# First block narrowed to one key tile, zero fills of the key and value caches dropped, and the opening's weight loads and packing reordered

A Trainium2 kernel in raw Bass, reviewed for correctness before it was run.

## The reference

~~~python
import math
import jax, jax.numpy as jnp
from jax import lax
import numpy as np
D_MODEL = 1024
BATCH = 1
SEQ = 1024
DEPTH = 1
MEM_LEN = 256
EPS = 1e-6
NEG = -1e30
MAX_POS_OFFSET = 4096
MLA_HEADS = 4
MLA_NOPE = 64
MLA_ROPE = 32
MLA_V = 64
MLA_Q_RANK = 192
MLA_KV_RANK = 128
MLA_OUT = MLA_HEADS * MLA_V
ROPE_THETA = 10000.0
LRU_WIDTH = 512
LRU_BLOCKS = 8
LRU_BLOCK = LRU_WIDTH // LRU_BLOCKS
CONV_W = 4
LRU_C = 8.0
DIFF_HEADS = 4
DIFF_DK = 32
DIFF_DV = 2 * DIFF_DK
DIFF_QK = DIFF_HEADS * 2 * DIFF_DK
DIFF_OUT = DIFF_HEADS * DIFF_DV
MIX_WIDTH = MLA_OUT + LRU_WIDTH + DIFF_OUT
IN_SPLITS = (
    MLA_Q_RANK,
    MLA_Q_RANK + MLA_KV_RANK,
    MLA_Q_RANK + MLA_KV_RANK + MLA_ROPE,
    MLA_Q_RANK + MLA_KV_RANK + MLA_ROPE + LRU_WIDTH,
    MLA_Q_RANK + MLA_KV_RANK + MLA_ROPE + 2 * LRU_WIDTH,
    MLA_Q_RANK + MLA_KV_RANK + MLA_ROPE + 2 * LRU_WIDTH + DIFF_QK,
    MLA_Q_RANK + MLA_KV_RANK + MLA_ROPE + 2 * LRU_WIDTH + 2 * DIFF_QK,
)
IN_WIDTH = MLA_Q_RANK + MLA_KV_RANK + MLA_ROPE + 2 * LRU_WIDTH + 2 * DIFF_QK + DIFF_OUT
N_BUCKETS = 32
MAX_DIST = 128
CROSS_HEADS = 4
CROSS_DH = D_MODEL // CROSS_HEADS
PEER_HEADS = 8
PEER_NKEYS = 128
PEER_EXPERTS = PEER_NKEYS * PEER_NKEYS
PEER_TOPK = 16
PEER_DQ = 128
Q_BLOCK = 128
TOKEN_BLOCK = 128
kernel_name = 'hybrid_mla_rglru_diffattn_peer'
def rmsnorm(x, g):
    x32 = x.astype(jnp.float32)
    y = x32 * lax.rsqrt(jnp.mean(x32 * x32, axis=-1, keepdims=True) + EPS)
    return (y * g.astype(jnp.float32)).astype(x.dtype)
def rope(x, pos):
    r = x.shape[-1]
    inv = ROPE_THETA ** (-jnp.arange(0, r, 2, dtype=jnp.float32) / r)
    ang = pos.astype(jnp.float32)[..., None] * inv
    if x.ndim == 4:
        ang = ang[:, :, None, :]
    cos, sin = jnp.cos(ang), jnp.sin(ang)
    x32 = x.astype(jnp.float32)
    x1, x2 = x32[..., : r // 2], x32[..., r // 2:]
    return jnp.concatenate([x1 * cos - x2 * sin, x1 * sin + x2 * cos], axis=-1).astype(x.dtype)
def t5_bucket(rel):
    n = jnp.maximum(-rel, 0)
    max_exact = N_BUCKETS // 2
    large = max_exact + (jnp.log(jnp.maximum(n, 1).astype(jnp.float32) / max_exact)
                         / math.log(MAX_DIST / max_exact) * (N_BUCKETS - max_exact)).astype(jnp.int32)
    large = jnp.minimum(large, N_BUCKETS - 1)
    return jnp.where(n < max_exact, n, large)
def causal_depthwise_conv(x, w, b):
    s = x.shape[1]
    xp = jnp.pad(x, ((0, 0), (CONV_W - 1, 0), (0, 0)))
    y = b
    for k in range(CONV_W):
        y = y + xp[:, k:k + s] * w[k]
    return y
def _linear_combine(c1, c2):
    a1, b1 = c1
    a2, b2 = c2
    return a1 * a2, a2 * b1 + b2
def rg_lru_branch(x_in, gate_in, conv_w, conv_b, w_a, b_a, w_x, b_x, lam):
    b, s, _ = x_in.shape
    xc = causal_depthwise_conv(x_in, conv_w, conv_b)
    xb = xc.reshape(b, s, LRU_BLOCKS, LRU_BLOCK)
    r = jax.nn.sigmoid(jnp.einsum('bsgi,gij->bsgj', xb, w_a) + b_a).reshape(b, s, LRU_WIDTH)
    i = jax.nn.sigmoid(jnp.einsum('bsgi,gij->bsgj', xb, w_x) + b_x).reshape(b, s, LRU_WIDTH)
    log_a = -LRU_C * r.astype(jnp.float32) * jax.nn.softplus(-lam.astype(jnp.float32))
    a = jnp.exp(log_a)
    u = jnp.sqrt(-jnp.expm1(2.0 * log_a)) * (i * xc).astype(jnp.float32)
    _, h = lax.associative_scan(_linear_combine, (a, u), axis=1)
    return h.astype(x_in.dtype) * jax.nn.gelu(gate_in, approximate=False)
def causal_block_attention(q_nope, q_rope, k_nope, k_rope, v_mla, q_d, k_d, v_d, positions, rel_bias, lam):
    b, s = positions.shape
    n_blocks = s // Q_BLOCK
    k_idx = jnp.arange(s)
    mla_scale = 1.0 / math.sqrt(MLA_NOPE + MLA_ROPE)
    diff_scale = 1.0 / math.sqrt(DIFF_DK)
    def one_block(blk):
        start = blk * Q_BLOCK
        sl = lambda t: lax.dynamic_slice_in_dim(t, start, Q_BLOCK, axis=1)
        q_idx = start + jnp.arange(Q_BLOCK)
        mask = k_idx[None, :] <= q_idx[:, None]
        s1 = (jnp.einsum('bqhd,bkhd->bhqk', sl(q_nope), k_nope)
              + jnp.einsum('bqhr,bkr->bhqk', sl(q_rope), k_rope)).astype(jnp.float32) * mla_scale
        p1 = jax.nn.softmax(jnp.where(mask, s1, NEG), axis=-1).astype(v_mla.dtype)
        o_mla = jnp.einsum('bhqk,bkhd->bqhd', p1, v_mla)
        rel = positions[:, None, :] - sl(positions)[:, :, None]
        bias = jnp.moveaxis(rel_bias[t5_bucket(rel)], -1, 1).astype(jnp.float32)
        s2 = jnp.einsum('bqhcd,bkhcd->bhcqk', sl(q_d), k_d).astype(jnp.float32) * diff_scale + bias[:, :, None]
        p2 = jax.nn.softmax(jnp.where(mask, s2, NEG), axis=-1)
        w = (p2[:, :, 0] - lam * p2[:, :, 1]).astype(v_d.dtype)
        o_diff = jnp.einsum('bhqk,bkhd->bqhd', w, v_d)
        return o_mla, o_diff
    o_mla, o_diff = lax.map(one_block, jnp.arange(n_blocks))
    o_mla = jnp.moveaxis(o_mla, 0, 1).reshape(b, s, MLA_HEADS, MLA_V)
    o_diff = jnp.moveaxis(o_diff, 0, 1).reshape(b, s, DIFF_HEADS, DIFF_DV)
    return o_mla, o_diff
def hybrid_mixer(h, positions, rel_bias, layer_idx, w_in, q_norm, w_uq, kv_norm, w_ukv,
                 conv_w, conv_b, w_a, b_a, w_x, b_x, lru_lambda, diff_lambda, diff_norm,
                 out_norm_mla, out_norm_lru, w_out):
    b, s, _ = h.shape
    c_q, c_kv, k_r, x_lru, g_lru, q_d, k_d, v_d = jnp.split(h @ w_in, IN_SPLITS, axis=-1)
    q = (rmsnorm(c_q, q_norm) @ w_uq).reshape(b, s, MLA_HEADS, MLA_NOPE + MLA_ROPE)
    q_nope, q_rope = q[..., :MLA_NOPE], rope(q[..., MLA_NOPE:], positions)
    kv = (rmsnorm(c_kv, kv_norm) @ w_ukv).reshape(b, s, MLA_HEADS, MLA_NOPE + MLA_V)
    k_nope, v_mla = kv[..., :MLA_NOPE], kv[..., MLA_NOPE:]
    k_rope = rope(k_r, positions)
    q_d = q_d.reshape(b, s, DIFF_HEADS, 2, DIFF_DK)
    k_d = k_d.reshape(b, s, DIFF_HEADS, 2, DIFF_DK)
    v_d = v_d.reshape(b, s, DIFF_HEADS, DIFF_DV)
    lam_init = 0.8 - 0.6 * math.exp(-0.3 * layer_idx)
    dl = diff_lambda.astype(jnp.float32)
    lam = jnp.exp(jnp.sum(dl[0] * dl[1])) - jnp.exp(jnp.sum(dl[2] * dl[3])) + lam_init
    o_mla, o_diff = causal_block_attention(q_nope, q_rope, k_nope, k_rope, v_mla,
                                           q_d, k_d, v_d, positions, rel_bias, lam)
    o_diff = (rmsnorm(o_diff, diff_norm) * (1.0 - lam_init)).reshape(b, s, DIFF_OUT)
    o_mla = rmsnorm(o_mla.reshape(b, s, MLA_OUT), out_norm_mla)
    o_lru = rmsnorm(rg_lru_branch(x_lru, g_lru, conv_w, conv_b, w_a, b_a, w_x, b_x, lru_lambda), out_norm_lru)
    y = jnp.concatenate([o_mla, o_lru, o_diff], axis=-1)
    return y @ w_out
def memory_cross_attention(h, mem_n, w_cq, w_ckv, w_co):
    b, s, d = h.shape
    m = mem_n.shape[1]
    q = (h @ w_cq).reshape(b, s, CROSS_HEADS, CROSS_DH)
    k, v = jnp.split(mem_n @ w_ckv, 2, axis=-1)
    k = k.reshape(b, m, CROSS_HEADS, CROSS_DH)
    v = v.reshape(b, m, CROSS_HEADS, CROSS_DH)
    sc = jnp.einsum('bshd,bmhd->bhsm', q, k).astype(jnp.float32) * (1.0 / math.sqrt(CROSS_DH))
    p = jax.nn.softmax(sc, axis=-1).astype(v.dtype)
    o = jnp.einsum('bhsm,bmhd->bshd', p, v).reshape(b, s, d)
    return o @ w_co
def peer_ffn(h, w_q, keys, u, v):
    b, s, d = h.shape
    q = (h @ w_q).reshape(b, s, PEER_HEADS, 2, PEER_DQ // 2)
    sc = jnp.einsum('bshcd,cnd->bshcn', q, keys).astype(jnp.float32)
    top_s, top_i = lax.top_k(sc, PEER_TOPK)
    cand = top_s[..., 0, :, None] + top_s[..., 1, None, :]
    best_s, best_c = lax.top_k(cand.reshape(b, s, PEER_HEADS, PEER_TOPK * PEER_TOPK), PEER_TOPK)
    ia = best_c // PEER_TOPK
    ib = best_c % PEER_TOPK
    experts = (jnp.take_along_axis(top_i[..., 0, :], ia, axis=-1) * PEER_NKEYS
               + jnp.take_along_axis(top_i[..., 1, :], ib, axis=-1))
    g = jax.nn.softmax(best_s, axis=-1).astype(h.dtype)
    n_blk = (b * s) // TOKEN_BLOCK
    hb = h.reshape(n_blk, TOKEN_BLOCK, d)
    eb = experts.reshape(n_blk, TOKEN_BLOCK, PEER_HEADS, PEER_TOPK)
    gb = g.reshape(n_blk, TOKEN_BLOCK, PEER_HEADS, PEER_TOPK)
    def block(args):
        xt, et, gt = args
        act = jax.nn.gelu(jnp.einsum('td,thkd->thk', xt, u[et]), approximate=False)
        return jnp.einsum('thk,thkd->td', gt * act, v[et])
    y = lax.map(block, (hb, eb, gb))
    return y.reshape(b, s, d)
def setup_inputs(seed: int = 0) -> dict:
    key = jax.random.key(seed)
    ks = jax.random.split(key, 40)
    f32 = jnp.float32
    L, D = DEPTH, D_MODEL
    def nrm(i, shape, scale):
        return jax.random.normal(ks[i], shape, f32) * scale
    def gain(i, shape):
        return 1.0 + 0.02 * jax.random.normal(ks[i], shape, f32)
    x = nrm(0, (BATCH, SEQ, D), 1.0)
    mem = nrm(1, (BATCH, MEM_LEN, D), 1.0)
    offset = jax.random.randint(ks[2], (BATCH, 1), 0, MAX_POS_OFFSET, dtype=jnp.int32)
    positions = offset + jnp.arange(SEQ, dtype=jnp.int32)[None, :]
    rel_bias = nrm(3, (N_BUCKETS, DIFF_HEADS), 0.2)
    norm_mix = gain(4, (L, D))
    w_in = nrm(5, (L, D, IN_WIDTH), D ** -0.5)
    mla_q_norm = gain(6, (L, MLA_Q_RANK))
    mla_w_uq = nrm(7, (L, MLA_Q_RANK, MLA_HEADS * (MLA_NOPE + MLA_ROPE)), MLA_Q_RANK ** -0.5)
    mla_kv_norm = gain(8, (L, MLA_KV_RANK))
    mla_w_ukv = nrm(9, (L, MLA_KV_RANK, MLA_HEADS * (MLA_NOPE + MLA_V)), MLA_KV_RANK ** -0.5)
    lru_conv_w = nrm(10, (L, CONV_W, LRU_WIDTH), CONV_W ** -0.5)
    lru_conv_b = nrm(11, (L, LRU_WIDTH), 0.01)
    lru_w_a = nrm(12, (L, LRU_BLOCKS, LRU_BLOCK, LRU_BLOCK), LRU_BLOCK ** -0.5)
    lru_b_a = nrm(13, (L, LRU_BLOCKS, LRU_BLOCK), 0.01)
    lru_w_x = nrm(14, (L, LRU_BLOCKS, LRU_BLOCK, LRU_BLOCK), LRU_BLOCK ** -0.5)
    lru_b_x = nrm(15, (L, LRU_BLOCKS, LRU_BLOCK), 0.01)
    a_pow = jax.random.uniform(ks[16], (L, LRU_WIDTH), f32, 0.9, 0.999)
    a0 = a_pow ** (1.0 / LRU_C)
    lru_lambda = jnp.log(a0) - jnp.log1p(-a0)
    diff_lambda = nrm(17, (L, 4, DIFF_DK), 0.1)
    diff_norm = gain(18, (L, DIFF_DV))
    out_norm_mla = gain(19, (L, MLA_OUT))
    out_norm_lru = gain(20, (L, LRU_WIDTH))
    w_out = nrm(21, (L, MIX_WIDTH, D), MIX_WIDTH ** -0.5)
    norm_cross = gain(22, (L, D))
    norm_mem = gain(23, (L, D))
    w_cq = nrm(24, (L, D, D), D ** -0.5)
    w_ckv = nrm(25, (L, D, 2 * D), D ** -0.5)
    w_co = nrm(26, (L, D, D), D ** -0.5)
    norm_ffn = gain(27, (L, D))
    peer_w_q = nrm(28, (L, D, PEER_HEADS * PEER_DQ), D ** -0.5)
    peer_keys = nrm(29, (L, 2, PEER_NKEYS, PEER_DQ // 2), (PEER_DQ // 2) ** -0.5)
    peer_u = nrm(30, (L, PEER_EXPERTS, D), D ** -0.5)
    peer_v = nrm(31, (L, PEER_EXPERTS, D), PEER_HEADS ** -0.5)
    norm_final = gain(32, (D,))
    return {'x': x, 'mem': mem, 'positions': positions, 'rel_bias': rel_bias,
            'norm_mix': norm_mix, 'w_in': w_in,
            'mla_q_norm': mla_q_norm, 'mla_w_uq': mla_w_uq, 'mla_kv_norm': mla_kv_norm, 'mla_w_ukv': mla_w_ukv,
            'lru_conv_w': lru_conv_w, 'lru_conv_b': lru_conv_b, 'lru_w_a': lru_w_a, 'lru_b_a': lru_b_a,
            'lru_w_x': lru_w_x, 'lru_b_x': lru_b_x, 'lru_lambda': lru_lambda,
            'diff_lambda': diff_lambda, 'diff_norm': diff_norm,
            'out_norm_mla': out_norm_mla, 'out_norm_lru': out_norm_lru, 'w_out': w_out,
            'norm_cross': norm_cross, 'norm_mem': norm_mem, 'w_cq': w_cq, 'w_ckv': w_ckv, 'w_co': w_co,
            'norm_ffn': norm_ffn, 'peer_w_q': peer_w_q, 'peer_keys': peer_keys,
            'peer_u': peer_u, 'peer_v': peer_v, 'norm_final': norm_final}
def reference(x, mem, positions, rel_bias, norm_mix, w_in, mla_q_norm, mla_w_uq, mla_kv_norm, mla_w_ukv,
              lru_conv_w, lru_conv_b, lru_w_a, lru_b_a, lru_w_x, lru_b_x, lru_lambda,
              diff_lambda, diff_norm, out_norm_mla, out_norm_lru, w_out,
              norm_cross, norm_mem, w_cq, w_ckv, w_co,
              norm_ffn, peer_w_q, peer_keys, peer_u, peer_v, norm_final):
    for l in range(DEPTH):
        h = rmsnorm(x, norm_mix[l])
        x = x + hybrid_mixer(h, positions, rel_bias, l, w_in[l], mla_q_norm[l], mla_w_uq[l],
                             mla_kv_norm[l], mla_w_ukv[l], lru_conv_w[l], lru_conv_b[l],
                             lru_w_a[l], lru_b_a[l], lru_w_x[l], lru_b_x[l], lru_lambda[l],
                             diff_lambda[l], diff_norm[l], out_norm_mla[l], out_norm_lru[l], w_out[l])
        h = rmsnorm(x, norm_cross[l])
        x = x + memory_cross_attention(h, rmsnorm(mem, norm_mem[l]), w_cq[l], w_ckv[l], w_co[l])
        h = rmsnorm(x, norm_ffn[l])
        x = x + peer_ffn(h, peer_w_q[l], peer_keys[l], peer_u[l], peer_v[l])
    return rmsnorm(x, norm_final)
_drawn_inputs = setup_inputs
def setup_inputs(seed=0):
    import zlib
    import numpy as np
    out = dict(_drawn_inputs(seed))
    spreads = {}
    factors = {'mla_q_norm': 4.084,
     'mla_kv_norm': 2.921,
     'lru_b_a': 8.0,
     'lru_b_x': 8.0,
     'diff_lambda': 8.0,
     'diff_norm': 4.633,
     'out_norm_mla': 4.093,
     'out_norm_lru': 3.354,
     'norm_cross': 8.0,
     'norm_mem': 7.977,
     'norm_ffn': 24.568,
     'norm_final': 7.491}
    for name, (base, spread) in spreads.items():
        noise = np.random.default_rng([zlib.crc32(name.encode()), seed]).standard_normal(out[name].shape)
        drawn = base * np.exp(spread * noise) if base else spread * noise
        out[name] = __import__('jax').numpy.asarray(drawn.astype(out[name].dtype))
    for name, factor in factors.items():
        out[name] = (out[name] * factor).astype(out[name].dtype)
    return out
~~~

## The kernel before

This version passed the check below.

Parts that the change does not touch are left out, as marked.

~~~python
import math
from contextlib import ExitStack
import concourse.bass as bass
import numpy as np
from concourse import mybir
F32 = mybir.dt.float32
I32 = mybir.dt.int32
U32 = mybir.dt.uint32
ALU = mybir.AluOpType
ACT = mybir.ActivationFunctionType
AX_X = mybir.AxisListType.X
P = 128
D = 1024
KT = D // P
SEQ = 1024
NB = SEQ // P
MEM = 256
MT = MEM // P
EPS = 1e-6
NEG = -1e30
MLA_H, NOPE, ROPE, MLA_V = 4, 64, 32, 64
Q_RANK, KV_RANK = 192, 128
MLA_SCALE = 1.0 / math.sqrt(NOPE + ROPE)
ROPE_THETA = 10000.0
LRU_W, LRU_G, CONV_W = 512, 64, 4
LT = LRU_W // P
DIFF_H, DK, DV = 4, 32, 64
DIFF_SCALE = 1.0 / math.sqrt(DK)
LAM_INIT = 0.8 - 0.6 * math.exp(-0.3 * 0)
CROSS_H = 4
CROSS_SCALE = 1.0 / math.sqrt(D // CROSS_H)
BUCKETS, MAX_DIST = 32, 128
HEADS, NKEYS, TOPK = 8, 128, 16
EXPERTS = HEADS * TOPK
HALF = 512
W_RING = 4
U_RING = 9
V_RING = 9
STEP = 8
STEPS = EXPERTS // STEP
IN_TILES = 17
MEM_SLICES = 4 * KT
BLOCK_SLICES = 2 * (IN_TILES + 4 * KT)
IN_SLICES = 2 * IN_TILES
CURVE = 2 * SEQ
PITCH = CURVE + P
_COLS = [("mix", KT), ("cross", KT), ("mem", KT), ("ffn", KT), ("qn", 2), ("kvn", 1), ("yn", KT), ("conv_w", CONV_W * LT),
         ("conv_b", LT), ("gate_b", 2 * LT), ("lam", LT), ("freq", 1), ("sign", 1)]
COL, N_COLS = {}, 0
# ... lines 50 to 58 left out
TWO_PI_A = 6.28125
TWO_PI_B = float(np.float32(np.round((2 * math.pi - TWO_PI_A) * 2 ** 21) / 2 ** 21))
TWO_PI_C = 2 * math.pi - TWO_PI_A - TWO_PI_B
ROUND = 1.5 * 2.0 ** 23
PIECES = [("norm_mix", 1.5), ("project_0", 3.9), ("project_1", 5.9), ("project_2", 4.2), ("latents", 0.9),
# ... lines 64 to 69 left out
FIRST_STAGES = ["norm_mix"] + [f"project_{g}" for g in range(5)]
NEXT_STAGES = ["next_square", "next_norm"] + [f"next_{g}" for g in range(5)]
FRONT_END = EXPERTS
# ... lines 73 to 84 left out
TENSOR_STOPS = [
# ... lines 86 to 133 left out
VECTOR_STOPS = [
# ... lines 135 to 183 left out
SCALAR_STOPS = [
    {"latents": (1, 7), "mla_up": (10,), "gates": (14, 18, 20), "mla_0": (28, 30), "mla_1": (30, 30), "mla_2": (32, 32),
     "mla_3": (32, 34), "diff_0": (34, 38, 42), "diff_1": (42, 42, 42), "diff_2": (47, 47, 48), "diff_3": (48, 51, 53),
     "norm_cross": (59,), "cross_q": (59, 60, 67), "cross_scores": (71,), "cross_mix": (73, 73, 74), "norm_ffn": (82,),
     "peer_q": (82, 84, 88), "next_square": (90,), "peer_scores": (90,), "next_0": (104, 109), "next_1": (114, 114),
     "next_2": (117, 120), "next_4": (125, 125), "choose_1": (125, 125)},
    {"latents": (1, 7), "mla_up": (10,), "gates": (14, 18, 20), "mla_0": (28, 30), "mla_1": (30, 30), "mla_2": (32, 32),
     "mla_3": (32, 34), "diff_0": (34, 38, 42), "diff_1": (42, 42, 42), "diff_2": (47, 47, 48), "diff_3": (48, 51, 53),
     "norm_cross": (59,), "cross_q": (59, 60, 67), "cross_scores": (71,), "cross_mix": (73, 73, 74), "norm_ffn": (82,),
     "peer_q": (82, 84, 88), "next_square": (90,), "peer_scores": (90,), "next_0": (104, 109), "next_1": (114, 114),
     "next_2": (117, 120), "next_4": (125, 125), "choose_1": (125, 125)},
    {"latents": (1, 7), "mla_up": (10,), "gates": (14, 18, 20), "mla_0": (28, 30), "mla_1": (30, 30), "mla_2": (32, 32),
     "mla_3": (32, 34), "diff_0": (34, 38, 42), "diff_1": (42, 42, 42), "diff_2": (47, 47, 48), "diff_3": (48, 51, 53),
     "norm_cross": (59,), "cross_q": (59, 60, 67), "cross_scores": (71,), "cross_mix": (73, 73, 74), "norm_ffn": (82,),
     "peer_q": (82, 84, 88), "next_square": (90,), "peer_scores": (90,), "next_0": (104, 109), "next_1": (114, 114),
     "next_2": (117, 120), "next_4": (125, 125), "choose_1": (125, 125)},
    {"latents": (1, 7), "mla_up": (10,), "gates": (14, 18, 20), "mla_0": (28, 30), "mla_1": (30, 30), "mla_2": (32, 32),
     "mla_3": (32, 34), "diff_0": (34, 38, 42), "diff_1": (42, 42, 42), "diff_2": (47, 47, 48), "diff_3": (48, 51, 53),
     "norm_cross": (59,), "cross_q": (59, 60, 67), "cross_scores": (71,), "cross_mix": (73, 73, 74), "norm_ffn": (82,),
     "peer_q": (82, 84, 88), "next_square": (90,), "peer_scores": (90,), "next_0": (104, 109), "next_1": (114, 114),
     "next_2": (117, 120), "next_4": (125, 125), "choose_1": (125, 125)},
    {"latents": (1, 7), "mla_up": (10,), "gates": (14, 18, 20), "mla_0": (28, 30), "mla_1": (30, 30), "mla_2": (32, 32),
     "mla_3": (32, 34), "diff_0": (34, 38, 42), "diff_1": (42, 42, 42), "diff_2": (47, 47, 48), "diff_3": (48, 51, 53),
     "norm_cross": (59,), "cross_q": (59, 60, 67), "cross_scores": (71,), "cross_mix": (73, 73, 74), "norm_ffn": (82,),
     "peer_q": (82, 84, 88), "next_square": (90,), "peer_scores": (90,), "next_0": (104, 109), "next_1": (114, 114),
     "next_2": (117, 120), "next_4": (125, 125), "choose_1": (125, 125)},
    {"latents": (1, 7), "mla_up": (10,), "gates": (14, 18, 20), "mla_0": (28, 30), "mla_1": (30, 30), "mla_2": (32, 32),
     "mla_3": (32, 34), "diff_0": (34, 38, 42), "diff_1": (42, 42, 42), "diff_2": (47, 47, 48), "diff_3": (48, 51, 53),
     "norm_cross": (59,), "cross_q": (59, 60, 67), "cross_scores": (71,), "cross_mix": (73, 73, 74), "norm_ffn": (82,),
     "peer_q": (82, 84, 88), "next_square": (90,), "peer_scores": (90,), "next_0": (104, 109), "next_1": (114, 114),
     "next_2": (117, 120), "next_4": (125, 125), "choose_1": (125, 125)},
    {"latents": (1, 7), "mla_up": (10,), "gates": (14, 18, 20), "mla_0": (28, 30), "mla_1": (30, 30), "mla_2": (32, 32),
     "mla_3": (32, 34), "diff_0": (34, 38, 42), "diff_1": (42, 42, 42), "diff_2": (47, 47, 48), "diff_3": (48, 51, 53),
     "norm_cross": (59,), "cross_q": (59, 60, 67), "cross_scores": (71,), "cross_mix": (73, 73, 74), "norm_ffn": (82,),
     "peer_q": (82, 84, 88), "peer_scores": (90,), "choose_1": (125, 125)},
]
CROSS_PACKS = 12
MEM_AT = [24] * 4 + [26] * 4 + [28] * 3 + [29] * 2 + list(range(31, 45)) + [51, 54, 57, 59, 59]
def pieces(p):
    return [i for i, at in enumerate(MEM_AT) if at == p]
LOOPS = [(1, 2, 2), (2, 3, 3), (3, 4, 4), (4, 5, 5), (5, 6, 6), (6, 7, 7), (7, 8, 8)]
GATE_LAG = 1
DIAG_LAG = STEP + 2
SUM_LAG = STEP + 5
GATHER_LAG = STEP + 4
SHARE = 8
TAIL = EXPERTS - 24
SUM_SLOTS = 7
ADD_SLOTS = 1
FIRST = EXPERTS // 2
NEAR = 4
PAIRS = NEAR * TOPK + (TOPK - NEAR) * NEAR
OUT_STEPS = 9
SUM_AT, SQUARE_AT, SCALE_AT, STORE_AT, HAND_AT = SUM_LAG, SUM_LAG + 1, SUM_LAG + 1, SUM_LAG + 3, SUM_LAG + 5
END = EXPERTS + SUM_LAG
def program(nc, x, wstream, columns, w_uq, w_ukv, w_gates, keys_t, ffn_gain, final_gain, mem, positions, pos_cols,
            rel_bias, diff_lambda, peer_u, peer_v, out):
    with ExitStack() as ctx:
        def sb(name, shape, dt=F32):
            return ctx.enter_context(nc.sbuf_tensor(name, shape, dt))
        def pb(name, cols):
            return ctx.enter_context(nc.psum_tensor(name, [P, cols], F32))
        def sem(name):
            return ctx.enter_context(nc.semaphore(name))
        rows = sb("rows", [P, U_RING + V_RING, D])
        u_rows, v_rows = rows[:, 0:U_RING, :], rows[:, U_RING:U_RING + V_RING, :]
        w_ring = sb("w_ring", [P, W_RING, 2 * HALF])
        ident = sb("ident", [P, P])
        ones = sb("ones", [P, P])
# ... lines 253 to 336 left out
        bias_d = nc.dram_tensor("bias_rows", (DIFF_H + 1, (SEQ + P) * PITCH), F32, kind="Internal").ap()
        bias_rows = bias_d.rearrange("h (r c) -> h r c", c=PITCH)
        slanted = bias_d[:, 1:1 + P * (PITCH + 1)].rearrange("h (p c) -> h p c", c=PITCH + 1)
        packed = nc.dram_tensor("packed", (BLOCK_SLICES // 2, P, 2 * HALF), F32, kind="Internal").ap()
        rope_d = nc.dram_tensor("rope_rows", (2, ROPE, SEQ), F32, kind="Internal").ap()
# ... lines 342 to 416 left out
        class Pace:
# ... lines 418 to 423 left out
            def to(self, r):
                if self.bp is not None:
                    for p in range(self.at, r):
                        self.position(self.bp, p)
                elif self.opening is not None:
                    for p in range(self.at, r):
                        self.opening(p)
                self.at = max(self.at, r)
            def part(self, share):
                self.to(int(self.first + share * (self.last - self.first)) if self.bp is None else next(self.ahead))
            def run(self, front, b):
                for name, self.first, self.last in spans():
# ... lines 436 to 445 left out
        def stages(front, last=False):
            return {n: f for n, f in front.items() if n not in FIRST_STAGES and not (last and n in NEXT_STAGES)}
        def row_of(bp, p, lag):
            j = p - lag
            if j >= 0:
                return (bp, j) if j < EXPERTS else (bp, None)
            return (bp, None) if isinstance(bp, int) and bp == 0 else (bp - 1, j + EXPERTS)
        def row_slot(b, j, ring):
            return (b * EXPERTS + j) % ring
        def row_landings(b, j, ring):
            return 16 * ((b * EXPERTS + j) // ring + 1)
        def ends_block(bp, p, at):
            return p == at and not (isinstance(bp, int) and bp == 0)
        wide = [NB]
        def key_tiles(b):
            return 2 if isinstance(b, int) and b == 0 else wide[0]
        def turn_groups(b):
            n = key_tiles(b)
            half = (n + 1) // 2 if n <= 4 else 4
            return [(0, half, ps_p[1][:, :]), (half, n, ps_s[:, HALF:] if n <= 4 else ps_p[1][:, :])]
        def wait_more(eng, semaphore, waited, n):
            eng.wait_ge(semaphore, eng.snap(waited) + n)
            eng.reg_add(waited, waited, n)
        block = ctx.enter_context(nc.Block())
        @block.sync
        def _(sp):
            def load_pair(i, n):
                ge(sp, w_used, n - 2 * W_RING + 2)
                dst = w_ring[:, slot_of(n), :]
                if n < MEM_SLICES + BLOCK_SLICES:
                    dst, src = dst.rearrange("p (s c) -> p s c", s=2), wstream[i:i + 2].rearrange("s p c -> p s c")
                else:
                    src = packed[(i - MEM_SLICES) // 2]
                sp.dma_start(dst, src).then_inc(w_landed[slot_of(n)], 16)
            def pack(first, last):
                for i in range(first, last):
                    src = wstream[MEM_SLICES + 2 * i:MEM_SLICES + 2 * i + 2].rearrange("s p c -> p s c")
                    sp.dma_start(packed[i].rearrange("p (s c) -> p s c", s=2), src)\
                      .then_inc(first_packed if i < IN_TILES else rest_packed, 16)
            sp.dma_start(cols[:, :], columns).then_inc(cols_in, 16)
            sp.dma_start(x_in[:, :], x[0:P, :]).then_inc(x_landed, 16)
            sp.dma_start(table[:, :], rel_bias.partition_broadcast(P)).then_inc(rows_in, 16)
            sp.dma_start(g_cur[:, 0:4 * DK], diff_lambda.partition_broadcast(P)).then_inc(rows_in, 16)
            for i in range(0, 2 * W_RING, 2):
                load_pair(MEM_SLICES + i, i)
            for t in range(MT):
                sp.dma_start(mem_x[t][:, :], mem[t * P:(t + 1) * P, :]).then_inc(mem_in, 16)
# ... lines 493 to 515 left out
            def store_rows():
# ... lines 517 to 531 left out
                sp.nop()
            def front_loads(b, c0, c1):
                for i in range(c0, c1, 2):
                    if b or i >= 2 * W_RING:
# ... lines 536 to 561 left out
            w_at = {"project_0": (0, 3), "project_1": (3, 7), "project_2": (7, 11), "project_3": (11, 15),
                    "project_4": (15, 17), "mix_out": (17, 25), "cross_q": (25, 33), "cross_out": (33, 41),
                    "peer_q": (41, 49)}
            ahead_slices = 2 * W_RING
            front = {n: (lambda b, r=r: front_loads(b, per_tile * r[0], per_tile * r[1])) for n, r in w_at.items()}
            for g in range(5):
                front[f"next_{g}"] = lambda b, g=g: front[f"project_{g}"](b + 1)
            def cross_q(b):
                load_x(b + 1)
                front_loads(b, per_tile * 25, per_tile * 33)
            def project_3(b):
                front_loads(b, per_tile * 11, per_tile * 15)
                if isinstance(b, int) and b == 0:
                    store_rope()
                load_rope(b)
            def project_4(b):
                front_loads(b, per_tile * 15, per_tile * 17)
                if isinstance(b, int) and b == 0:
                    for i in range(0, 2 * W_RING, 2):
                        load_pair(i, IN_SLICES + i)
                    store_curves()
                    store_rows()
                    load_bias(b, DIFF_H)
                    load_bias(b, 0)
                    return
                load_bias(b, DIFF_H)
                front_loads(b, per_tile * 17, per_tile * 17 + ahead_slices)
            def opening(p):
                for i in pieces(p):
                    if i % 2 == 0:
                        continue
                    pack(i - 1, i + 1)
                    i += 2 * W_RING - 1
                    if i < MEM_SLICES:
                        load_pair(i, IN_SLICES + i)
                    else:
                        front_loads(0, IN_SLICES + (i - MEM_SLICES), IN_SLICES + (i - MEM_SLICES) + 2)
            def mix_out(b):
                front_loads(b, per_tile * 17 + ahead_slices, per_tile * 25)
            front["project_3"], front["project_4"], front["mix_out"], front["cross_q"] = project_3, project_4, mix_out, cross_q
            for h in range(1, DIFF_H):
                front[f"diff_{h - 1}"] = lambda b, h=h: load_bias(b, h)
            mask_tiles = [2]
            def first_next(b):
                sp.wait_ge(first_packed, 16 * IN_TILES)
                front_loads(1, 0, per_tile * 3)
            pace = Pace(None, opening)
            pace.run(front | {"cross_scores": lambda b: pack(MEM_SLICES, MEM_SLICES + CROSS_PACKS),
                              "top_0": lambda b: pack(MEM_SLICES + CROSS_PACKS, BLOCK_SLICES // 2), "next_0": first_next}, 0)
            pace = Pace(None)
            front["latents"] = lambda b: load_bias(b, 0)
            sp.wait_ge(rest_packed, 16 * (BLOCK_SLICES // 2 - IN_TILES))
            for first, last, wide[0] in LOOPS:
                mask_tiles[0] = max(n for f, _, n in LOOPS if f <= last)
                if first == NB - 1:
                    front["cross_q"] = lambda b: front_loads(b, per_tile * 25, per_tile * 33)
                with sp.Fori(first, last) as b:
                    pace.run(stages(front, last=first == NB - 1), b)
            sp.wait_ge(fin_stored, 16 * NB)
        @block.gpsimd
        def _(pool):
            pool.memset(ident[:, :], 0.0).then_inc(pool_step, 1)
            pool.iota(away_i.bitcast(I32), [[0, 1]], base=P - 1, channel_multiplier=-1).then_inc(consts_made, 1)
            pool.iota(iota_i[:, :], [[1, TOPK]], base=0, channel_multiplier=0).then_inc(consts_made, 1)
            pool.wait_ge(pool_step, 1)
            pool.affine_select(out=ident[:, :], in_=ident[:, :], compare_op=ALU.not_equal, fill=1.0, base=0,
                               pattern=[[-1, P]], channel_multiplier=1).then_inc(consts_made, 1)
            pool.iota(counted.bitcast(I32), [[1, BUCKETS // 2 + 1]], base=0, channel_multiplier=0).then_inc(consts_made, 1)
            for k, start in enumerate(bucket_starts() + [3.0e38]):
                if k >= BUCKETS // 2:
                    pool.memset(limits[:, k + 1:k + 2], start).then_inc(pre["limits"], 1)
            pool.memset(conv_in[:, :, 0:CONV_W - 1], 0.0).then_inc(cleared, 1)
            pool.memset(h_last[:, :], 0.0).then_inc(cleared, 1)
            pool.wait_ge(pre["flag"], 1)
            for t in (k_mla[:, :, P:], k_diff[:, :, P:], v_mla[:, 1:, :], v_diff[:, 1:, :]):
                pool.memset(t, 0.0).then_inc(cleared, 1)
            pool.memset(curve[DIFF_H][:, 0:SEQ], 0.0).then_inc(pre["blank"], 1)
            for h in range(DIFF_H, -1, -1):
                pool.memset(curve[h][:, SEQ:CURVE], NEG).then_inc(pre["blank"], 1)
            waited = dict.fromkeys((u_used, ids_handed, v_ids_handed), 0)
            def wait_next(semaphore):
                waited[semaphore] += 1
                pool.wait_ge(semaphore, waited[semaphore])
            def gather_u(b, j):
                wait_next(u_used)
                slot = row_slot(b, j, U_RING)
                pool.indirect_dma_start(u_rows[:, slot, :], None, peer_u,
                                        bass.IndirectOffsetOnAxis(ap=ids_u[:, j:j + 1], axis=0)).then_inc(u_landed[slot], 16)
            def gather_v(b, j):
                slot = row_slot(b, j, V_RING)
                before = b * EXPERTS + j - V_RING
                if before >= 0:
                    held, row = before // EXPERTS, before % EXPERTS
                    if on_vector(held, row):
                        pool.wait_ge(v_added, ADD_SLOTS + adds_before(held, row) + 1)
                    else:
                        pool.wait_ge(v_used, SUM_SLOTS + sums_before(held, row) + 1)
                ids = ids_u if j < FIRST else ids_v
                pool.indirect_dma_start(v_rows[:, slot, :], None, peer_v,
                                        bass.IndirectOffsetOnAxis(ap=ids[:, j:j + 1], axis=0)).then_inc(v_landed[slot], 16)
            def retrieve(b, more):
# ... lines 663 to 669 left out
                for k in range(GATHER_LAG):
                    if more and k == 0:
                        wait_next(ids_handed)
                    if more:
# ... lines 674 to 740 left out
        def _(pe):
# ... lines 742 to 760 left out
            def mem_piece(i):
# ... lines 762 to 770 left out
                else:
                    n, kt = divmod(i - 2 * KT, KT)
                    if kt == 0:
                        pe.wait_ge(pre["k_out"], 4 if n else 2)
                    w = mem_slice(i)
                    for t in range(MT):
# ... lines 777 to 871 left out
                    for i in range(LT):
                        ins = pe.matmul(ps_p[a][:, i * P:(i + 1) * P], wgate[:, a, i, :], lru_x[:, i, :], start=True, stop=True)
                    ins.then_inc(gate_ps, 1)
            def recur(b):
                pace.part(0.5)
                pe.wait_ge(lru_sq, b + 1)
                for i in range(LT):
                    ins = pe.matmul(ps_p[0][:, 0:P], ones[:, :], lru_t[:, i, :], start=(i == 0), stop=(i == LT - 1))
                ins.then_inc(lru_sum, 1)
            def turn_p(b, m, src):
                for g, (t0, t1, bank) in enumerate(turn_groups(b)):
                    if g and key_tiles(b) > 4:
                        pe.wait_ge(pT_made, 16 * b + (2 * m + 1))
                    for t in range(t0, t1):
                        ins = pe.transpose(bank[:, (t - t0) * P:(t - t0 + 1) * P], src[:, t * P:(t + 1) * P], ident[:, :])
                    ins.then_inc(p_turned, 1)
            def key_spans(b):
                n = key_tiles(b) * P
                return [(c, min(c + 512, n)) for c in range(0, n, 512)]
            def scores(b, n):
                ge(pe, s_max, 12 * b + n)
                for c0, c1 in key_spans(b):
                    if n < MLA_H:
                        ins = pe.matmul(ps_s[:, c0:c1], q_mla[0:NOPE + ROPE, n, :], k_mla[:, n, c0:c1], start=True, stop=True)
                    else:
                        half = n - MLA_H
                        r = DK * (half % 4)
                        ins = pe.matmul(ps_s[:, c0:c1], q_diff[r:r + DK, half // 4, :], k_diff[r:r + DK, half // 4, c0:c1],
                                        start=True, stop=True)
                ins.then_inc(s_ps, 1)
            def values(b, m, bank, v, h):
                pe.wait_ge(pT_made, 16 * b + (2 * m + 2))
                for t in range(key_tiles(b)):
                    ins = pe.matmul(bank[:, h * DV:(h + 1) * DV], pT[:, t, :], v[:, t, h * DV:(h + 1) * DV],
                                    start=(t == 0), stop=(t == key_tiles(b) - 1))
                ins.then_inc(pv_ps, 1)
            def mla(b, h):
                if h == 0:
                    pe.wait_ge(q_nope, b + 1)
# ... lines 911 to 1011 left out
            for h in range(4):
                front[f"mla_{h}"] = lambda b, h=h: mla(b, h)
                front[f"diff_{h}"] = lambda b, h=h: diff(b, h)
            def add_row(bp, p):
                bp, j = row_of(bp, p, SUM_LAG)
                if j is not None and not on_vector(bp, j):
                    n = sums_before(bp, j)
                    pe.wait_ge(diag_made, n + 1)
# ... lines 1020 to 1024 left out
                        ins = pe.matmul(ps_sum[:, c * 512:(c + 1) * 512], diag[:, n % 4, :], v_rows[:, slot, c * 512:(c + 1) * 512],
                                        start=(j == 0), stop=(n == sums_before(bp + 1, 0) - 1), skip_group_check=True)
                    ins.then_inc(v_used, 1)
            pe.nop().then_inc(v_used, SUM_SLOTS)
            pe.wait_ge(ones_made, 1)
            pe.wait_ge(consts_made, 3)
            def first_project():
                project(0, 0, 0, 3)
                curves()
            def second_project():
                project(0, 1, 3, 4)
                turn_mem()
            def first_up():
                pe.wait_ge(consts_in, 96)
                mla_up(0)
            def first_mla():
                pe.wait_ge(cleared, 6)
                mla(0, 0)
            pace = Pace(add_row, opening, TENSOR_STOPS)
            pace.run(front | {"project_0": lambda b: first_project(), "project_1": lambda b: second_project(),
                              "mla_up": lambda b: first_up(), "mla_0": lambda b: first_mla()}, 0)
            for pace.body, (first, last, wide[0]) in enumerate(LOOPS):
                if first == 2:
                    front["mla_up"] = later_up
                if first == NB - 1:
                    front["peer_scores"] = last_scores
                with pe.Fori(first, last) as b:
                    pace.start(b - 1)
                    pace.run(stages(front, last=first == NB - 1), b)
            pace.start(NB - 1)
            pace.to(SUM_LAG - 1)
            pe.wait_ge(handed, NB)
            spread(gain_line, gain_spread)
            pace.to(END)
        @block.scalar
        def _(act):
            def copy(dst, src, scale=1.0):
                return act.activation(dst, src, ACT.Copy, scale=scale)
            def square_x(b, n):
                if n == 0:
                    act.wait_ge(x_landed, 16 * b + 16)
                else:
                    act.wait_ge(out_added, 4 * b + 2 * n)
                act.activation((xs if n else e1)[:, :], (x_next if n else x_in)[:, :], ACT.Square, accum_out=small[:, n:n + 1]).then_inc(squared, 1)
            def square_mem():
                for t in range(MT):
                    act.wait_ge(mem_in, 16 * MT)
                    if t:
                        act.wait_ge(pre["square"], t)
                    act.activation(pT[:, :, :].rearrange("p a b -> p (a b)"), mem_x[t][:, :], ACT.Square,
                                   accum_out=small[:, 122 + t:123 + t]).then_inc(pre["square"], 1)
            def out_curves():
                act.wait_ge(pre["curve_ps"], 1)
                for h in range(DIFF_H):
                    copy(curve[h][:, 0:near], bc(h_cur[:, h * P:h * P + 1], [P, near]))
                    copy(curve[h][:, near:SEQ], h_cur[:, h * P:(h + 1) * P]).then_inc(pre["curve"], 1)
            def early_exps():
                act.wait_ge(pre["abs"], 1)
# ... lines 1083 to 1085 left out
            def spread_angles():
                act.wait_ge(cols_in, 16)
                at, own = slice(COL["freq"], COL["freq"] + 2), slice(NOPE, NOPE + ROPE)
                for a in (0, 1, 3):
                    copy(cols[a * ROPE:(a + 1) * ROPE, at], cols[own, at]).then_inc(pre["spread"], 1)
            def rope_sines():
                for c, t in enumerate((cosines, sines)):
# ... lines 1093 to 1099 left out
            def opening(p):
                for i in pieces(p - 1):
                    i += 1
                    if i <= 2 * KT and i % 4 == 0:
                        f = i // 4 - 1
                        act.wait_ge(w_used, IN_SLICES + 4 * (f + 1))
                        copy(mem_k[:, 2 * f:2 * f + 2, :].rearrange("p a b -> p (a b)"), mem_banks[f][:, :])\
                            .then_inc(pre["k_out"], 1)
                    elif i in (3 * KT, 4 * KT):
                        n = i // KT - 3
                        act.wait_ge(w_used, IN_SLICES + 2 * KT + KT * (n + 1))
                        for t in range(MT):
                            copy(mem_v[:, t, n * 512:(n + 1) * 512], mem_banks[2 * n + t][:, :]).then_inc(pre["v_out"], 1)
            def project_0(b):
                pace.part(1)
                act.wait_ge(w_used, products(b, 6))
                copy(latent.rearrange("p a t -> p (a t)"), ps_p[0][:, 0:3 * P])
                copy(k_swap[NOPE:NOPE + ROPE, :], ps_p[0][96:128, P:2 * P]).then_inc(proj_out[0], 1)
            def project_1(b):
                pace.part(1)
                act.wait_ge(w_used, products(b, 14))
                copy(q_diff.rearrange("p a t -> p (a t)"), ps_p[1][:, 0:2 * P], DIFF_SCALE)
                copy(k_diff[:, :, bass.ds(b * P, P)], ps_p[1][:, 2 * P:4 * P].rearrange("p (a t) -> p a t", a=2)).then_inc(proj_out[1], 1)
            def project_2(b):
                pace.part(1)
                act.wait_ge(w_used, products(b, 22))
                copy(conv_in[:, :, CONV_W - 1:], ps_p[0][:, :].rearrange("p (a t) -> p a t", a=LT)).then_inc(proj_out[2], 1)
            def project_3(b):
                pace.part(1)
# ... lines 1129 to 1131 left out
            def project_4(b):
                pace.part(1)
                act.wait_ge(w_used, products(b, 34))
                copy(v_diff[:, bass.ds(b, 1), :].rearrange("p a c -> p (a c)"), ps_p[0][:, 0:2 * P]).then_inc(proj_out[4], 1)
            def mla_up(b):
                act.wait_ge(up_q, b + 1)
                copy(e1[NOPE:NOPE + ROPE, 0:512], ps_p[1][96:128, :]).then_inc(q_swap, 1)
                copy(q_mla[0:NOPE, :, :].rearrange("p a t -> p (a t)"), ps_p[1][0:NOPE, :], MLA_SCALE).then_inc(q_nope, 1)
                act.wait_ge(up_k, b + 1)
                copy(k_mla[0:NOPE, :, bass.ds(b * P, P)], ps_p[0][0:NOPE, :].rearrange("p (a t) -> p a t", a=MLA_H)).then_inc(kv_out, 1)
                act.wait_ge(up_v, b + 1)
                copy(v_mla[:, bass.ds(b, 1), :].rearrange("p a c -> p (a c)"), ps_up).then_inc(kv_out, 1)
            def gates(b):
                pace.part(0.1)
# ... lines 1146 to 1155 left out
                for i in range(LT):
                    ins = act.activation(lru_t[:, i, :], lru_t[:, i, :], ACT.Tanh, bias=lru_c[:, LT + i:LT + i + 1],
                                         scale=lru_c[:, LT + i:LT + i + 1])
                ins.then_inc(decay_out, 1)
                pace.part(0.5)
                act.wait_ge(root_in, b + 1)
                act.activation(lru_t.rearrange("p a t -> p (a t)"), lru_t.rearrange("p a t -> p (a t)"), ACT.Sqrt).then_inc(root_out, 1)
            def exp_scores(b, n, buf):
                act.wait_ge(s_max, 12 * b + n + 1)
                keys_n = key_tiles(b) * P
                act.activation(buf[:, 0:keys_n], buf[:, 0:keys_n], ACT.Exp, bias=small[:, 32 + n:33 + n],
                               accum_out=small[:, 48 + n:49 + n]).then_inc(s_exp, 1)
            def out_pT(b, m):
                for g, (t0, t1, bank) in enumerate(turn_groups(b)):
                    act.wait_ge(p_turned, 16 * b + (2 * m + g + 1))
                    copy(pT[:, t0:t1, :].rearrange("p a t -> p (a t)"), bank[:, 0:(t1 - t0) * P]).then_inc(pT_made, 1)
            def mla(b, h):
                for n in ((0, 1), (2,), (3,), ())[h]:
                    exp_scores(b, n, (e0, e1)[n % 2])
                pace.part(0.4)
                out_pT(b, h)
            def diff(b, h):
                exp_scores(b, 4 + 2 * h, e0)
                pace.part(0.2)
                exp_scores(b, 5 + 2 * h, e1)
                pace.part(0.65)
                out_pT(b, 4 + h)
            def queries(b, n):
                for g in range(2):
                    pace.part((g + 1) / 2)
                    act.wait_ge(w_used, products(b, (50, 82)[n] + 8 * (g + 1)))
                    copy(feat_a[:, g * 512:(g + 1) * 512], ps_p[g][:, :], CROSS_SCALE if n == 0 else 1.0).then_inc(q_out, 1)
            def cross_scores(b):
                act.wait_ge(c_max, b + 1)
# ... lines 1190 to 1193 left out
            def cross_mix(b):
                pace.part(0.6)
                for g in range(2):
                    act.wait_ge(c_turned, 2 * b + g + 1)
                    copy(pT[:, 4 * g:4 * g + 4, :].rearrange("p a t -> p (a t)"), ps_p[g][:, :]).then_inc(c_pT, 1)
                pace.part(1)
                for g in range(2):
                    act.wait_ge(co_ps, 2 * b + g + 1)
                    copy(feat_b[:, g * 512:(g + 1) * 512], ps_p[g][:, :]).then_inc(co_out, 1)
            def peer_scores(b):
                act.wait_ge(rooted, b + 1)
                for g in range(2):
                    act.wait_ge(k_ps, 2 * b + g + 1)
                    copy((e0, e1)[g][:, :], ps_s[:, :], small[:, 105:106]).then_inc(k_out, 1)
            def choose(b):
                pace.part(0.5)
# ... lines 1210 to 1273 left out
        def _(dve):
# ... lines 1275 to 1420 left out
            def latents(b):
                dve.wait_ge(proj_out[0], b + 1)
                dve.tensor_tensor(pT[:, 0:3, :], latent, latent, ALU.mult).then_inc(lat_sq, 1)
                pace.part(0.7)
                dve.wait_ge(lat_sum, b + 1)
# ... lines 1426 to 1434 left out
            def mla_up(b):
# ... lines 1436 to 1439 left out
                dve.tensor_tensor(k_mla[rr, :, bass.ds(b * P, P)], bc(pT[rr, 3:4, :], [ROPE, MLA_H, P]),
                                  bc(pT[rr, 4:5, :], [ROPE, MLA_H, P]), ALU.add).then_inc(k_rope, 1)
                cos, sin = (bc(rope_t[rr, c:c + 1, :], [ROPE, MLA_H, P]) for c in range(2))
                straight = e1[rr, 512:1024].rearrange("p (a t) -> p a t", a=MLA_H)
# ... lines 1444 to 1489 left out
            def masked_max(b, n, buf, bias):
# ... lines 1491 to 1494 left out
                dve.tensor_scalar(small[:, 32 + n:33 + n], small[:, 16 + n:17 + n], -1.0, None, ALU.mult).then_inc(s_max, 1)
            def mla(b, h):
                if h == 0:
                    dve.wait_ge(bias_landed[0], 48 * b + 16)
                for n in ((0, 1), (2,), (3,), ())[h]:
                    if n >= 2:
                        dve.wait_ge(p_turned, 16 * b + 2 * (n - 1))
                    masked_max(b, n, (e0, e1)[n % 2], bias_t[:, 0, :])
                if h == MLA_H - 2:
                    dve.nop().then_inc(bias_used, 1)
            def diff(b, h):
                dve.wait_ge(bias_landed[(h + 1) % 2], (32, 48)[h % 2] * b + 16 * ((h + 1) // 2 + 1))
                bias = bias_t[:, (h + 1) % 2, :]
                dve.wait_ge(p_turned, 16 * b + (2 * (4 + h) if h else 2 * 3))
                masked_max(b, 4 + 2 * h, e0, bias)
                pace.part(0.2)
                if h == 0:
                    dve.wait_ge(p_turned, 16 * b + 2 * 4)
                masked_max(b, 5 + 2 * h, e1, bias)
                dve.nop().then_inc(bias_used, 1)
# ... lines 1515 to 1570 left out
            def top16(values, indices, sources, share0, share1):
                n = len(sources)
                for first in (0, 8):
# ... lines 1574 to 1580 left out
                    for v, i, s in zip(values, indices, sources):
                        dve.max_index(i[:, first:first + 8], v[:, first:first + 8], s).then_inc(top_step, 1)
                        if first == 0:
                            dve.match_replace(s, v[:, 0:8], s, -3.0e38).then_inc(top_step, 1)
                    wait_more(dve, top_step, top_waited, 2 * n if first == 0 else n)
            def top(b, g):
                pace.part(0.2)
# ... lines 1588 to 1723 left out
            def first_latents():
# ... lines 1725 to 1730 left out
                decays()
                dve.wait_ge(cleared, 2)
            first_columns()
            pace = Pace(position, None, VECTOR_STOPS)
# ... lines 1735 to 1753 left out
def kernel(x, mem, positions, rel_bias, norm_mix, w_in, mla_q_norm, mla_w_uq, mla_kv_norm, mla_w_ukv, lru_conv_w, lru_conv_b,
# ... lines 1755 to 1758 left out
    A = np.asarray
# ... lines 1760 to 1813 left out
    aps = {k: nc.dram_tensor("in_" + k, v.shape, mybir.dt.from_np(v.dtype), kind="ExternalInput").ap() for k, v in ins.items()}
    out = nc.dram_tensor("out", (SEQ, D), F32, kind="ExternalOutput").ap()
# ... lines 1816 to 1819 left out
~~~

## The change

The first query block attends only to its own 128 keys, so scoring a second, zero-filled key tile is wasted work. The change sets block 0 to one key tile, removes the Pool memsets that padded the K and V caches, and lets the single transpose group post both of its semaphore counts at once. On the sync queue, two memory-projection weight pairs are loaded before `store_rows()`, and the remaining loads go ahead of the packing copies. More of the packing moves from the cross-attention stage to the later top-k stage.

~~~diff
--- before.py
+++ after.py
@@ -216,9 +216,10 @@
      "mla_3": (32, 34), "diff_0": (34, 38, 42), "diff_1": (42, 42, 42), "diff_2": (47, 47, 48), "diff_3": (48, 51, 53),
      "norm_cross": (59,), "cross_q": (59, 60, 67), "cross_scores": (71,), "cross_mix": (73, 73, 74), "norm_ffn": (82,),
      "peer_q": (82, 84, 88), "peer_scores": (90,), "choose_1": (125, 125)},
 ]
-CROSS_PACKS = 12
+CROSS_PACKS = 4
+EARLY_SLICES = 4
 MEM_AT = [24] * 4 + [26] * 4 + [28] * 3 + [29] * 2 + list(range(31, 45)) + [51, 54, 57, 59, 59]
 def pieces(p):
     return [i for i, at in enumerate(MEM_AT) if at == p]
 LOOPS = [(1, 2, 2), (2, 3, 3), (3, 4, 4), (4, 5, 5), (5, 6, 6), (6, 7, 7), (7, 8, 8)]
@@ -457,11 +458,13 @@
         def ends_block(bp, p, at):
             return p == at and not (isinstance(bp, int) and bp == 0)
         wide = [NB]
         def key_tiles(b):
-            return 2 if isinstance(b, int) and b == 0 else wide[0]
+            return 1 if isinstance(b, int) and b == 0 else wide[0]
         def turn_groups(b):
             n = key_tiles(b)
+            if n == 1:
+                return [(0, 1, ps_p[1][:, :])]
             half = (n + 1) // 2 if n <= 4 else 4
             return [(0, half, ps_p[1][:, :]), (half, n, ps_s[:, HALF:] if n <= 4 else ps_p[1][:, :])]
         def wait_more(eng, semaphore, waited, n):
             eng.wait_ge(semaphore, eng.snap(waited) + n)
@@ -579,8 +582,10 @@
                 if isinstance(b, int) and b == 0:
                     for i in range(0, 2 * W_RING, 2):
                         load_pair(i, IN_SLICES + i)
                     store_curves()
+                    for i in range(2 * W_RING, 2 * W_RING + EARLY_SLICES, 2):
+                        load_pair(i, IN_SLICES + i)
                     store_rows()
                     load_bias(b, DIFF_H)
                     load_bias(b, 0)
                     return
@@ -589,20 +594,20 @@
             def opening(p):
                 for i in pieces(p):
                     if i % 2 == 0:
                         continue
+                    at = i + 2 * W_RING - 1
+                    if at >= MEM_SLICES:
+                        front_loads(0, IN_SLICES + (at - MEM_SLICES), IN_SLICES + (at - MEM_SLICES) + 2)
+                    elif at >= 2 * W_RING + EARLY_SLICES:
+                        load_pair(at, IN_SLICES + at)
                     pack(i - 1, i + 1)
-                    i += 2 * W_RING - 1
-                    if i < MEM_SLICES:
-                        load_pair(i, IN_SLICES + i)
-                    else:
-                        front_loads(0, IN_SLICES + (i - MEM_SLICES), IN_SLICES + (i - MEM_SLICES) + 2)
             def mix_out(b):
                 front_loads(b, per_tile * 17 + ahead_slices, per_tile * 25)
             front["project_3"], front["project_4"], front["mix_out"], front["cross_q"] = project_3, project_4, mix_out, cross_q
             for h in range(1, DIFF_H):
                 front[f"diff_{h - 1}"] = lambda b, h=h: load_bias(b, h)
-            mask_tiles = [2]
+            mask_tiles = [1]
             def first_next(b):
                 sp.wait_ge(first_packed, 16 * IN_TILES)
                 front_loads(1, 0, per_tile * 3)
             pace = Pace(None, opening)
@@ -632,10 +637,8 @@
                     pool.memset(limits[:, k + 1:k + 2], start).then_inc(pre["limits"], 1)
             pool.memset(conv_in[:, :, 0:CONV_W - 1], 0.0).then_inc(cleared, 1)
             pool.memset(h_last[:, :], 0.0).then_inc(cleared, 1)
             pool.wait_ge(pre["flag"], 1)
-            for t in (k_mla[:, :, P:], k_diff[:, :, P:], v_mla[:, 1:, :], v_diff[:, 1:, :]):
-                pool.memset(t, 0.0).then_inc(cleared, 1)
             pool.memset(curve[DIFF_H][:, 0:SEQ], 0.0).then_inc(pre["blank"], 1)
             for h in range(DIFF_H, -1, -1):
                 pool.memset(curve[h][:, SEQ:CURVE], NEG).then_inc(pre["blank"], 1)
             waited = dict.fromkeys((u_used, ids_handed, v_ids_handed), 0)
@@ -883,9 +886,9 @@
                     if g and key_tiles(b) > 4:
                         pe.wait_ge(pT_made, 16 * b + (2 * m + 1))
                     for t in range(t0, t1):
                         ins = pe.transpose(bank[:, (t - t0) * P:(t - t0 + 1) * P], src[:, t * P:(t + 1) * P], ident[:, :])
-                    ins.then_inc(p_turned, 1)
+                    ins.then_inc(p_turned, 2 // len(turn_groups(b)))
             def key_spans(b):
                 n = key_tiles(b) * P
                 return [(c, min(c + 512, n)) for c in range(0, n, 512)]
             def scores(b, n):
@@ -1036,14 +1039,11 @@
                 turn_mem()
             def first_up():
                 pe.wait_ge(consts_in, 96)
                 mla_up(0)
-            def first_mla():
-                pe.wait_ge(cleared, 6)
-                mla(0, 0)
             pace = Pace(add_row, opening, TENSOR_STOPS)
             pace.run(front | {"project_0": lambda b: first_project(), "project_1": lambda b: second_project(),
-                              "mla_up": lambda b: first_up(), "mla_0": lambda b: first_mla()}, 0)
+                              "mla_up": lambda b: first_up()}, 0)
             for pace.body, (first, last, wide[0]) in enumerate(LOOPS):
                 if first == 2:
                     front["mla_up"] = later_up
                 if first == NB - 1:
@@ -1167,9 +1167,10 @@
                                accum_out=small[:, 48 + n:49 + n]).then_inc(s_exp, 1)
             def out_pT(b, m):
                 for g, (t0, t1, bank) in enumerate(turn_groups(b)):
                     act.wait_ge(p_turned, 16 * b + (2 * m + g + 1))
-                    copy(pT[:, t0:t1, :].rearrange("p a t -> p (a t)"), bank[:, 0:(t1 - t0) * P]).then_inc(pT_made, 1)
+                    copy(pT[:, t0:t1, :].rearrange("p a t -> p (a t)"), bank[:, 0:(t1 - t0) * P])\
+                        .then_inc(pT_made, 2 // len(turn_groups(b)))
             def mla(b, h):
                 for n in ((0, 1), (2,), (3,), ())[h]:
                     exp_scores(b, n, (e0, e1)[n % 2])
                 pace.part(0.4)
~~~

## The check

The check is the build for the chip, then a run in the instruction-level simulator with its race detector on. The run must end, and the outputs must be finite and agree with the reference within bounds. The ways it can end:

A. it passes
B. a data race: two accesses to the same memory (SBUF, PSUM or DRAM) that nothing orders, a PSUM bank conflict among them
C. a semaphore race: a wait that different increments can meet, or an increment or clear that is not ordered with a wait and can change what the wait sees
D. deadlock or hang: instructions wait on each other for ever, whether the build finds the cycle, the simulator stops, or the run times out
E. NaN or inf turns up in an output or on the way
F. wrong values: finite, but they differ from the reference by more than the check allows
G. a read of memory that was never written or still holds another tile's data, or an access out of bounds
H. the build refuses the kernel: no space, an operand or instruction that the hardware rules do not allow, or a check of the builder such as low-precision accumulation
I. the chip stops the program with an error

## The review, before the run

**Mask width for block 1 (least trust).** `mask_tiles = [2]` becomes `[1]`. Inside the loops it is set by `mask_tiles[0] = max(n for f, _, n in LOOPS if f <= last)`. For `(1, 2, 2)` that gives 3, although block 1 reads only 2 tiles. The extra tile exists because the causal mask is fetched one block ahead: `next_4` calls `front["project_4"](b + 1)`, and `project_4` issues `load_bias(b, DIFF_H)`.

Block 0's run also executes `next_4`, since only `next_0` is replaced there. So block 1's mask is loaded while `mask_tiles[0]` still holds its initial value. By the loop's own formula that value must be 2; the old 2 served both blocks.

The loops never reload that mask. `stages()` drops the `project_*` stages, and the loop's `latents` loads only bias head 0.

The body of `load_bias` is not shown. If it sizes the mask by `mask_tiles[0]`, as the name implies, block 1 gets columns 0:128. DVE then calls `masked_max(..., bias_t[:, 0, :])` over `key_tiles(1)*P` = 256 columns.

Nothing else would fill columns 128:256 of slot 0. Block 0's mask and its heads 1 and 3 also have one tile now. `bias_landed[0]` still reaches 48·1+16, because it counts DMAs and not columns, so no wait catches the short load.

Unwritten SBUF reads as NaN in the simulator. The NaN would pass into the Exp, and so into block 1's MLA output. If `bias_t` shares storage with opening scratch, the stale data would be finite and block 1's diagonal tile would be masked wrongly.

**Removed memsets: safe.** Every entry of `LOOPS` is one trip with b+1 tiles, so block b reads only cache tiles 0..b, each already written. `cleared` now ends at 2. The visible DVE wait is `cleared, 2`, and the `cleared, 6` wait left with `first_mla`.

**Transpose semaphores: safe.** For block 0, `turn_groups` returns one group and `2 // 1` posts 2 on both `p_turned` and `pT_made`. ACT waits for 2m+1 and PE `values` waits for 2m+2. With eight turns per block the totals stay 16, so the `16 * b` bases hold. `ps_p[1]` is still reused from turn to turn under the same `pT_made` protocol, and the `ps_s` half is simply unused.

**Early loads and deadlock.** `load_pair(8, 42)` waits for `w_used` 36 and `load_pair(10, 44)` for 38. The pieces at position 24 are 0..3, which take `w_used` from 34 to 38. Their weights are in the first two of the four pairs already issued at `i = 0, 2, 4, 6`. SP now holds `store_rows` and the first mask behind this. PE likely reaches position 24 ahead of the MLA work, and `scores(0, 0)` needs no mask. A cycle is unlikely, but `spans()`, which paces block 0, is hidden.

**Ring order: safe.** `opening` skips `at` = 8 and 10 and resumes at 12 with n = 46, so pairs stay in order with none repeated or missing. From `at` = 32 the front loads cover 34..41, and `mix_out` continues at 34 + 8 = 42.

**Packing counts: safe.** Opening issues 32 packs, cross 4 and `top_0` 13, for 49 in all. `first_packed` still gets 17 and `rest_packed` 32. Putting loads before packs changes only issue order. The Trainium skill's page "DMA: Bandwidth & Descriptors" says the issuing queues share the same 16 engines, so this is a latency choice.

**Shapes and numerics.** One-tile score, Exp and value ranges derive from `key_tiles(b)` wherever shown. For block 0 the dropped keys carried weight zero. No dtype changes.

The strongest suspicion is the prefetched mask, and no shown line closes it. NaN is its likeliest sign, then stale finite data.

A 0.24, B 0.04, C 0.03, D 0.06, E 0.37, F 0.13, G 0.11, H 0.02, I 0.00

Forecast: E.

## The result

The version read memory that it had not written, or went out of bounds.

~~~text
RuntimeError: Attempt to read data for sbuf tensor bias_t (id: 28) accessed memory that's partially uninitialized
~~~

## The repair

A later version passed the same check. Against the failing version:

~~~diff
--- before.py
+++ after.py
@@ -600,19 +600,19 @@
                         front_loads(0, IN_SLICES + (at - MEM_SLICES), IN_SLICES + (at - MEM_SLICES) + 2)
                     elif at >= 2 * W_RING + EARLY_SLICES:
                         load_pair(at, IN_SLICES + at)
                     pack(i - 1, i + 1)
             def mix_out(b):
                 front_loads(b, per_tile * 17 + ahead_slices, per_tile * 25)
             front["project_3"], front["project_4"], front["mix_out"], front["cross_q"] = project_3, project_4, mix_out, cross_q
             for h in range(1, DIFF_H):
                 front[f"diff_{h - 1}"] = lambda b, h=h: load_bias(b, h)
-            mask_tiles = [1]
+            mask_tiles = [2]
             def first_next(b):
                 sp.wait_ge(first_packed, 16 * IN_TILES)
                 front_loads(1, 0, per_tile * 3)
             pace = Pace(None, opening)
             pace.run(front | {"cross_scores": lambda b: pack(MEM_SLICES, MEM_SLICES + CROSS_PACKS),
                               "top_0": lambda b: pack(MEM_SLICES + CROSS_PACKS, BLOCK_SLICES // 2), "next_0": first_next}, 0)
             pace = Pace(None)
             front["latents"] = lambda b: load_bias(b, 0)
             sp.wait_ge(rest_packed, 16 * (BLOCK_SLICES // 2 - IN_TILES))
~~~

## Why

**The fault.** The line is `mask_tiles = [1]`. The value looks like block 0's own width, to match `return 1 if isinstance(b, int) and b == 0 else wide[0]`. But the list is also in force when block 1's mask is fetched, during block 0's run.

**Order of events on the sync queue.**

1. Block 0's run starts with `mask_tiles[0]` at 1. `project_4(0)` issues `load_bias(b, DIFF_H)` for block 0's mask.
2. The same run later reaches `next_4`. Of the `next_` stages, only `next_0` is replaced in that run, so `next_4` is `lambda b, g=g: front[f"project_{g}"](b + 1)`, which is `project_4(1)`. It skips the block-0 branch and issues `load_bias(1, DIFF_H)`. The value is still 1.
3. The assignment `mask_tiles[0] = max(n for f, _, n in LOOPS if f <= last)` comes only after that run. For `(1, 2, 2)` it gives 3, which is block 2's width. So each value serves the block that is fetched ahead, and the value before the loops must be at least 2.
4. No later stage fetches block 1's mask again. `stages()` removes `project_4`, and the loop's `latents` loads head 0.

**The arithmetic.** Block 1 has `key_tiles` = 2, so 256 keys. With one tile fetched, slot 0 of `bias_t` holds columns 0 to 127. The MLA stage passes `bias_t[:, 0, :]` to `masked_max`. Slot 0 otherwise receives heads 1 and 3, by `bias_t[:, (h + 1) % 2, :]`. In block 0 these too appear to be one tile wide now, so columns 128 to 255 were never written. A read of 256 columns is then half written, which agrees with "sbuf tensor bias_t" and "partially uninitialized".

The wait `bias_landed[0], 48 * b + 16` cannot catch this. It counts completed transfers, and the short transfer completes like any other.

**The repair.** Its one line, `mask_tiles = [2]`, fetches two tiles for block 1 before the loops begin. That removes the missing columns at their source, so it is a cure and does not merely silence the check. Block 0's mask is again fetched one tile wider than block 0 needs, which does no harm.

Everything else in the change stays in the passing version. So the one-tile block 0, the dropped memsets, the doubled semaphore increments, the early weight pairs and the new packing split do not by themselves fail the check. The one-tile block 0 bears on the form of the failure, if heads 1 and 3 of block 0 were thereby narrowed and no longer wrote columns 128 to 255.

**Not settled.** The message names the tensor but neither the instruction nor the columns. The bodies of `load_bias` and `masked_max` are left out, so the exact width of each transfer and the stopped read are inferred from the names, the loop's formula and the one-line repair.

## On a chip

Yes, by the code: the short fetch would still complete and release the wait, and block 1 would apply whatever bytes lay in columns 128 to 255 as the causal mask of its own diagonal tile. That could let later keys through, distort the scores or bring in NaN, and no shown line would raise an error. This rests on the code and on the inferred width of the fetch, and no chip run is shown.

## The review in hindsight

The review named the cause and gave it the least trust. The deciding step was reading the loop's formula as a width for the block fetched ahead: "By the loop's own formula that value must be 2; the old 2 served both blocks." It also saw that `next_4` still runs in block 0 and that nothing reloads the mask.

It chose the wrong letter. It went from "Unwritten SBUF reads as NaN in the simulator" to a NaN passing through the Exp, and gave E 0.37 against 0.11 for G. It had itself just argued that columns 128:256 of slot 0 would never be written. The first event in that account is the vector engine's read of those columns, before any NaN can reach an output. The tool stopped at a read of `bias_t`, which fits that account though the message does not name the instruction.

The finite-stale alternative, which supported F at 0.13, rested on `bias_t` perhaps sharing storage with scratch. No shown line supports that, and the message reports uninitialised bytes.

## What to carry to other kernels

When the width of the first trip shrinks, look for every prefetch that the first trip issues on behalf of the second, and size it by the block that will read it. A variable set before a loop and reassigned inside it by a look-ahead formula should be checked against that same formula for its initial value. A semaphore that counts completed transfers says nothing of how many columns they brought. Where a read covers bytes that no write reached, the simulator may stop at the read itself, before any NaN shows in an output.
